# A change to a kernel

A Trainium2 kernel in raw Bass. Each change is traced through the code before it is run; then its result is given, and at the end why.

## The inputs

From the reference program:

~~~python
D_MODEL = 1024
BATCH = 1
SEQ = 512
DEPTH = 1
HEAD_DIM = 128
HEADS_PER_GROUP = 4
ATTN_GROUPS = ((128, 1), (512, 4), (2048, 16))
N_ATTN_GROUPS = len(ATTN_GROUPS)
ATTN_HEADS = HEADS_PER_GROUP * N_ATTN_GROUPS
ATTN_QK_WIDTH = ATTN_HEADS * HEAD_DIM
ATTN_OUT_WIDTH = HEADS_PER_GROUP * HEAD_DIM
BLOCK = 128
ROPE_THETA = 500000.0
ROPE_DIM = HEAD_DIM // 4
SSM_WIDTH = 512
SSM_GROUP = 16
SSM_GROUPS = SSM_WIDTH // SSM_GROUP
SSM_STATE = 64
DT_MIN = 0.001
DT_MAX = 0.1
D_FF = -(-8 * D_MODEL // (3 * 256)) * 256
PLE_DIM = 256
EPS = 1e-6
IN_WIDTH = 3 * ATTN_QK_WIDTH + SSM_WIDTH + 2 * D_MODEL
D_RNN = 1280
RNN_BLOCK = 64
N_RNN_BLOCKS = D_RNN // RNN_BLOCK
CONV_WIDTH = 4
LRU_C = 8.0
N_HEADS_MLA = 16
QK_NOPE = 64
QK_ROPE = 32
V_HEAD = 64
Q_LORA = 384
KV_LORA = 256
ROPE_THETA_2 = 10000.0
Q_BLOCK = 128
D_FF_2 = 2816
FFN_CONV = 3
D_IN = D_RNN + Q_LORA + KV_LORA + QK_ROPE + 2 * D_MODEL
_drawn_inputs = setup_inputs
def setup_inputs(seed=0):
    out = dict(first_inputs(seed))
    for name, value in second_inputs(seed + 1).items():
        if name != "x":
            out[name + "_2"] = value
    return out
def setup_inputs(seed=0):
    import zlib
    import numpy as np
    out = dict(_drawn_inputs(seed))
    spreads = {}
    factors = {'g_mix': 4.196,
     'a_re': 64.0,
     'a_im': 3.316,
     'log_dt': 3.399,
     'b_re': 4.681,
     'b_im': 4.644,
     'c_re': 4.599,
     'c_im': 4.662,
     'b_ada_2': 3.9,
     'norm1_g_2': 8.0,
     'conv_b_2': 7.179,
     'b_gate_a_2': 64.0,
     'b_gate_x_2': 59.294,
     'q_norm_g_2': 8.0,
     'w_uq_2': 2.888,
     'kv_norm_g_2': 8.0,
     'norm2_g_2': 8.0,
     'ffn_conv_b_2': 34.467,
     'final_g_2': 7.57}
    for name, (base, spread) in spreads.items():
        noise = np.random.default_rng([zlib.crc32(name.encode()), seed]).standard_normal(out[name].shape)
        drawn = base * np.exp(spread * noise) if base else spread * noise
        out[name] = __import__('jax').numpy.asarray(drawn.astype(out[name].dtype))
    for name, factor in factors.items():
        out[name] = (out[name] * factor).astype(out[name].dtype)
    return out
~~~

## The kernel

This version passes the check below. Parts that the changes do not touch are left out, as marked.

~~~python
import math
from contextlib import ExitStack
import numpy as np
import concourse.bass as bass
from concourse import mybir
F32 = mybir.dt.float32
F32R = mybir.dt.float32r
BF16 = mybir.dt.bfloat16
I32 = mybir.dt.int32
ALU = mybir.AluOpType
ACT = mybir.ActivationFunctionType
AX = mybir.AxisListType.X
ADD, SUB, MUL, MAX, MIN = ALU.add, ALU.subtract, ALU.mult, ALU.max, ALU.min
T = 512
CB = 8
W = CB * 128
NRAW, NHL = 4, 3
NTILE = 80
NCHUNK = 286
# ... lines 20 to 25 left out
SMALL = [("g_mix", 8), ("g_ffn", 8), ("g_final", 8), ("n1", 8), ("n2", 8), ("gf2", 8), ("b_ada", 48),
         ("convw", 40), ("convb", 10), ("ba", 10), ("bx", 10), ("lru", 10), ("qg", 3), ("kg", 2),
         ("fcw", 132), ("fcb", 44), ("dskip", 4), ("are", 16), ("aim", 16), ("ldt", 16),
# ... lines 29 to 32 left out
    SOFF[_n] = _o
    _o += _w
NSMALL = _o
HALF, S_N1, S_N2, S_GF = 94, 32, 40, 48
ST_M, ST_D, ST_1, ST_2, ST_R1, ST_R12, ST_V2, ST_K, ST_Q, ST_N3, ST_F, ST_SP, ST_MM, ST_MD = (
# ... lines 38 to 54 stand in the diff
class Counts:
    def __init__(self, nc, ctx):
        self.nc, self.ctx = nc, ctx
        self.sems, self.total, self.value, self.known = {}, {}, {}, None
    def sem(self, kind):
# ... lines 60 to 63 left out
    def sig(self, kind, *key, by=1):
        name = SHARED.get(kind, kind)
        n = self.total.get(name, 0) + by
        self.total[name] = n
        if (kind,) + key in self.value:
            raise ValueError(f"{kind} {key} twice")
        self.value[(kind,) + key] = n
        return self.sem(kind), by
    def at(self, kind, *key):
        if self.known is None:
            return self.sem(kind), 1
        return self.sem(kind), self.known[(kind,) + key]
# ... lines 76 to 83 left out
X_RAW = range(51, 59)
XG, RBS = [(22, 23), (24, 25), (26, 27), (28, 29), (67, 68), (69, 70), (71, 72), (73, 74)], 66
N1 = [(2 * k, 2 * k + 1) for k in range(8)]
U = range(16, 20)
# ... lines 88 to 93 left out
QT, KT, VT, VN, PT_, PR = (51, 54), (52, 55), (53, 56), (57, 58), (61, 62), (59, 60)
# ... lines 95 to 113 left out
QL, KL = [(49, 50), (30, 31), (72, 73)], [(32, 33), (47, 48)]
# ... lines 115 to 132 left out
def program(nc, blocks, wst, xT, pT, small, consts, pos1, pos2, cT, wadaT, bcmp, ccmp, gblk, spare, spare2, us, ys, out):
    ctx = ExitStack()
    with ctx:
        def sb(name, shape, dt=F32):
            return ctx.enter_context(nc.sbuf_tensor(name, shape, dt))
        raw = sb("raw", [128, NRAW * W])
        whi = sb("whi", [128, NHL * W], F32R)
        wlo = sb("wlo", [128, NHL * W], F32R)
        sm = sb("sm", [128, NSMALL])
        ident = sb("ident", [128, 128])
# ... lines 143 to 145 left out
        mod = sb("mod", [128, 48])
# ... lines 147 to 156 left out
        B = [ctx.enter_context(nc.psum_tensor(f"bank{i}", [128, 512], F32))[:, :] for i in range(8)]
        counts = Counts(nc, ctx)
        sig, at = counts.sig, counts.at
        def now(kind):
            return counts.sem(kind), counts.total[kind]
        def F(i, n=1):
            return tf[i] if n == 1 else wide[i]
        def R(i):
            return tr[i]
        def col(name, i=0, n=1):
            return sm[:, SOFF[name] + i:SOFF[name] + i + n]
        def half(ap, c):
            return ap[:, 256 * c:256 * c + 256].rearrange("p (i c) -> p i c", i=16)
        first, done = {}, {}
        def made(name, m):
            return at("blk", done[name, m])
        def chunk_at(name, m):
            return first.get((name, m), 0) // CB
        def on_pool(c):
            return first.get(("uq", 0), 10 ** 6) // CB <= c <= first.get(("pm", 2), 0) // CB
        def lo_at(c):
            return at("log" if on_pool(c) else "lov", c)
        m_prev, m_diag, m_blk = 0, 128, 256
        def prob(h, n):
            o = 1280 * (h % 2) + (1152, 896, 512, 0)[n]
            return wide[PM][:, o:o + (n + 1) * 128]
        def tensor(e):
            count = [0]
            def blk(name, k, m, bank, hi, lo, start, stop):
# ... lines 186 to 192 stand in the diff
                done[name, m] = n
                o = c % NHL * W + n % CB * 128
                e.matmul(bank, whi[:, o:o + 128], hi, start=start, stop=False)
                e.matmul(bank, whi[:, o:o + 128], lo, start=False, stop=False)
                e.matmul(bank, wlo[:, o:o + 128], hi, start=False, stop=stop).then_inc(*sig("blk", n))
            def proj(name, m, bank, ops, ks=None, k0=0, need=None):
                for k in range(len(ops)) if ks is None else ks:
                    if need:
                        e.wait_ge(*at("oplo", need, k))
                    hi, lo = ops[k]
                    blk(name, k0 + k, m, bank, R(hi), R(lo), k == 0, k == len(ops) - 1)
            def proj2(a, ma, ba, b, mb, bb, ops, need, k0=0):
                for k in range(len(ops)):
                    proj(a, ma, ba, ops, [k], k0, need)
                    proj(b, mb, bb, ops, [k], k0)
# ... lines 208 to 218 left out
            def total3(name, tmp, bank):
                e.wait_ge(*at("sq", name, 7))
                for j in range(4):
                    ins = e.matmul(bank[:, j:j + 1], F(tmp)[:, j * 128:(j + 1) * 128], ones[:, 0:1], start=False, stop=True,
                                   skip_group_check=True)
                ins.then_inc(*sig("tot", name))
            def busy(bank, n):
                for _ in range(n):
                    e.matmul(bank[:, 128:256], ones[:, :], ones[:, :], start=True, stop=True)
            def spread(name, dg, bank):
                e.wait_ge(*at("dg", name))
                e.matmul(bank, ones[:, :], F(dg), start=True, stop=True).then_inc(*sig("rb", name))
            def turn(bank, tile, n, kind, *key):
                for c in range(n):
# ... lines 233 to 247 stand in the diff
                if a < 12:
                    return at(("q_sb", "k_sb", "v_sb")[part], a)
                return at("gate", s - 36)
            def score(b, part):
                h, g = b // 3, b % 3
                q, k = F(QT[b % 2]), F(KT[b % 2])
                bank = B[2 + part]
                if part == 0:
                    e.wait_ge(*at("ropek", b))
                    if b == 0:
                        e.wait_ge(*at("masks"))
                    else:
                        e.wait_ge(*at("o_sb", b - 1))
                elif b >= 3:
                    e.wait_ge(*at("pt1", b - 3))
                if g == 0:
                    parts = [[(0, 0, 128, m_diag), (1, 128, 256, m_prev)], [(2, 0, 256, m_prev), (3, 256, 256, m_prev)]][part]
                else:
                    parts = [(n, n * 128, 128, m_diag if g == 1 else m_blk) for n in range(4)]
                for n, o, w, mo in parts:
                    k0 = (n - 1) * 128 if w == 256 else n * 128
                    e.matmul(bank[:, o:o + w], q[:, n * 128:(n + 1) * 128], k[:, k0:k0 + w], start=True, stop=False)
                    ins = e.matmul(bank[:, o:o + w], identb[:, :], maskb[:, mo:mo + w], start=False, stop=True)
                ins.then_inc(*sig("sc", b, part))
            def values(b):
                g = b % 3
                e.wait_ge(*at("pt1" if g == 0 else "pt0", b))
                vn, p0, p1 = F(VN[b % 2]), F(PT_[0]), F(PT_[1])
                for n in range(4):
                    if g:
                        src, keys = p0[:, n * 128:(n + 1) * 128], [n]
                    elif n < 2:
                        src, keys = p0[:, n * 128:(2 * n + 1) * 128], [0] if n == 0 else [0, 1]
                    else:
                        src, keys = p1[:, (n - 2) * 256:(n - 1) * 256], [n - 1, n]
# ... lines 283 to 286 left out
            def ssm_turn(j):
                e.wait_ge(*at("bl", j))
                if j:
                    e.wait_ge(*at("ssm_t", j - 1))
                for c in range(2):
                    turn(B[5 + c], BL[c], 4, "bTp", j, c)
            def ssm_direct(j):
                e.wait_ge(*at("cp", j))
                e.wait_ge(*at("brep", j, 1))
                if j:
                    e.wait_ge(*at("y4", j - 1))
# ... lines 298 to 303 left out
            def ssm_b(j):
                e.wait_ge(*at("bT", j, 1))
# ... lines 306 to 311 left out
            def ssm_c(j):
                e.wait_ge(*at("T", j, 3))
                e.wait_ge(*at("state", j))
# ... lines 315 to 320 left out
            def rows(kind, g):
                bank = B[2 + g]
                if kind:
                    e.wait_ge(*at("rows_sb", 0, g))
# ... lines 325 to 331 left out
            def share(h):
                if h == 0:
                    e.wait_ge(*at("wts"))
                    e.wait_ge(*at("sel_r"))
# ... lines 336 to 339 left out
            for a in range(17):
                b = a - 1
                att = 0 <= b < 12
# ... lines 343 to 345 left out
                for part in range(3):
                    s = 3 * a + part
                    m = part * 12 + a % 3 * 4 + a // 3 if a < 12 else 40 + s - 36
                    if a == 0 and part < 2:
                        if part == 0:
                            proj2("in", 0, B[0], "in", 12, B[1], N1, "n1")
# ... lines 352 to 358 stand in the diff
                    if att and part == 2 and b % 3 == 0:
                        e.wait_ge(*at("p", b, 1))
# ... lines 361 to 372 stand in the diff
                    if part == 1 and phase == 1:
                        ssm_direct(j)
                    if part == 1 and att:
                        e.wait_ge(*at("vn", b))
                        e.wait_ge(*at("p", b, 0))
                        turn(B[4], PR[0], 3 if b % 3 == 0 else 4, "ptr0", b)
                    if part == 2:
                        if att:
# ... lines 381 to 385 left out
                    if a == 13 and part < 2:
# ... lines 387 to 414 left out
            for hf in range(2):
# ... lines 416 to 422 left out
                for k in range(11):
                    if k == 0:
                        ba, bb = bank("h_fd", hf, 0), bank("h_fd", hf, 1)
                    e.wait_ge(*at("oplo", "fa", 11 * hf + k))
# ... lines 427 to 471 left out
            for hf in range(2):
                bs = [bank("uv_a" if j % 2 else "uv_v", hf, j) for j in range(4)]
                for k in range(2):
# ... lines 475 to 484 left out
                    hi, lo = KL[k]
# ... lines 486 to 659 left out
            for hf in range(2):
# ... lines 661 to 669 left out
                for k in range(11):
                    e.wait_ge(*at("oplo", "ua", 11 * hf + k))
# ... lines 672 to 681 left out
        def scalar(e):
            ready = [0]
            def prep(b):
                for c in range(ready[0], min(b // CB + 3, NCHUNK)):
                    e.wait_ge(*at("w%d" % (c % NRAW), c))
                    if c >= NHL:
                        e.wait_ge(*at("blk", CB * (c - NHL + 1) - 1))
                    e.activation(whi[:, c % NHL * W:(c % NHL + 1) * W], raw[:, c % NRAW * W:(c % NRAW + 1) * W],
                                 ACT.Copy).then_inc(*sig("hi", c))
                    ready[0] = c + 1
            def start_of(name, m):
                prep(first.get((name, m), 0))
            def square(name, k, src, acc, tmp, scale=1.0):
                if k > 2:
                    e.wait_ge(*at("acc", name, k - 2))
# ... lines 697 to 726 stand in the diff
            e.activation(F(RC1), F(44), ACT.Sin).then_inc(*sig("cos", 1))
            def exps(b, part):
                g = b % 3
                h = b // 3
                if g:
                    parts = [(n, n * 128, 128) for n in range(4)]
                else:
                    parts = [[(0, 0, 128), (1, 128, 256)], [(2, 0, 256), (3, 256, 256)]][part]
                e.wait_ge(*at("neg", b, part))
                for n, o, w in parts:
                    c = ST_D + g * 16 + n * 4 + h
                    ins = e.activation(F(PR[part])[:, o:o + w], B[2 + part][:, o:o + w], ACT.Exp, scale=SCALE,
                                       bias=scl[:, 4 * (b % 2) + n:4 * (b % 2) + n + 1], accum_out=stat[:, c:c + 1])
                ins.then_inc(*sig("p", b, part))
            def gate(j):
                e.wait_ge(*made("in", 40 + j))
                e.activation(F(GATE[j]), B[j % 2], ACT.Copy if j < 7 else ACT.Sigmoid).then_inc(*sig("gate", j))
            def rows(kind, g):
                e.wait_ge(*at("rows", kind, g))
                d = DIL[g]
                src = B[2 + g][0:4, :]
                src = src if d == 1 else src.rearrange("p (r l) -> p l r", r=d)
                e.activation(nat(F(ROWS[kind][g])[0:4, :], d), src, ACT.Copy).then_inc(*sig("rows_sb", kind, g))
# ... lines 750 to 752 left out
            def ssm_b(j):
                for c in range(2):
                    e.wait_ge(*at("bTp", j, c))
                    e.activation(F(BT[c]), B[5 + c], ACT.Copy).then_inc(*sig("bT", j, c))
            def ssm_again(j):
                e.wait_ge(*at("bl", j))
                for c in range(2):
                    src = F(BL[c]).rearrange("p (k r c) -> p k r c", k=4, r=4)[:, :, 0:1, :].to_broadcast([128, 4, 4, 32])
                    e.activation(F(BREP[c]).rearrange("p (k r c) -> p k r c", k=4, r=4), src, ACT.Copy).then_inc(
                        *sig("brep", j, c))
            def ssm_direct(j):
                e.wait_ge(*at("direct", j))
                t, b7 = (x.rearrange("p (k c) -> p k c", k=4) for x in (F(TT), B[7]))
                for r in range(4):
                    rs, o = slice(32 * r, 32 * r + 32), 32 * (3 - r)
                    e.activation(t[rs, :, o:128], b7[rs, :, 0:128 - o], ACT.Copy).then_inc(*sig("T", j, r))
            def ssm_y(j):
                e.wait_ge(*at("c", j))
                e.activation(F(Y4), B[7], ACT.Copy).then_inc(*sig("y4", j))
            for a in range(17):
                b = a - 1
                att = 0 <= b < 12
# ... lines 775 to 782 left out
                if 2 <= a <= 13:
                    d = DIL[(a - 2) % 3]
                    e.wait_ge(*at("pv", a - 2))
                    src = B[2] if d == 1 else B[2].rearrange("p (r l) -> p l r", r=d)
                    e.activation(nat(F(O[(a - 2) % 3][(a - 2) // 3]), d), src, ACT.Copy).then_inc(*sig("o_sb", a - 2))
                if 1 <= a <= 12:
                    d = DIL[b % 3]
                    e.wait_ge(*made("in", 24 + b % 3 * 4 + b // 3))
                    e.activation(perm(F(VT[b % 2]), d), nat(B[(3 * b + 2) % 2], d), ACT.Copy).then_inc(*sig("v_sb", b))
# ... lines 792 to 795 left out
                if a == 14:
                    for g in range(3):
                        e.wait_ge(*at("rel", g))
# ... lines 799 to 801 left out
                if a < 12:
                    d = DIL[a % 3]
                    start_of("in", 12 + m0)
                    e.wait_ge(*made("in", m0))
                    if a:
                        e.wait_ge(*at("ropek", a - 1))
                    e.activation(F(RN)[0:32, :], B[3 * a % 2][0:32, :], ACT.Copy).then_inc(*sig("qn", a))
                    e.activation(perm(F(QT[a % 2]), d), nat(B[3 * a % 2], d), ACT.Copy).then_inc(*sig("q_sb", a))
# ... lines 810 to 1114 left out
            for m in range(8):
                if m >= 2:
                    start_of("pm", m)
                e.wait_ge(*at("gmla", m))
# ... lines 1119 to 1132 left out
            for k in range(8):
                e.wait_ge(*at("w", "n3", k))
                e.activation(R(N1[k][0]), F(CU[k % 3]), ACT.Identity, bias=mod[:, 24 + k:25 + k]).then_inc(*sig("ophi", "n3", k))
            prep(first.get(("up", 0), 0) + 8)
            p = 0
            for hf in range(2):
                for m in range(11 * hf, 11 * hf + 11):
# ... lines 1140 to 1144 left out
                    e.wait_ge(*made("up", m))
                    if m >= 3:
                        e.wait_ge(*at("oplo", "ua", m - 3))
                    e.activation(F(CG[m % 3]), B[p % 4], ACT.Identity, bias=col("fcb", m), scale=col("fcw", 88 + m)).then_inc(
# ... lines 1149 to 1153 left out
                    e.wait_ge(*made("up", 22 + m))
                    e.activation(F(CU[m % 3]), B[(p + 1) % 4], ACT.Identity, bias=col("fcb", 22 + m),
                                 scale=col("fcw", 110 + m)).then_inc(*sig("cv1", m))
# ... lines 1157 to 1169 left out
        def vector(e):
            ready = [0]
            def prep(b):
                for c in range(ready[0], min(b // CB + 3, NCHUNK)):
                    ready[0] = c + 1
                    if not on_pool(c):
                        h = c % NHL * W
                        e.wait_ge(*at("hi", c))
                        e.tensor_tensor(wlo[:, h:h + W], raw[:, c % NRAW * W:(c % NRAW + 1) * W], whi[:, h:h + W].bitcast(F32),
                                        SUB).then_inc(*sig("lov", c))
            def start_of(name, m):
                prep(first.get((name, m), 0))
            def then(ins):
                ins.then_inc(*sig("dve", counts.total.get("dve", 0)))
                e.wait_ge(*now("dve"))
            def add_up(name, k, acc, tmp):
# ... lines 1186 to 1188 left out
                e.tensor_tensor(F(acc), F(acc), F(tmp[k % 2]), ADD).then_inc(*sig("acc", name, k))
            def variance(name, bank, width, so):
                e.wait_ge(*at("tot", name))
                e.tensor_scalar(stat[:, so:so + 4], bank[:, 0:4], 1.0 / width, 1e-6, MUL, ADD).then_inc(*sig("var", name))
            def diagonal(name, so, tile):
                e.wait_ge(*at("rstd", name))
                e.tensor_tensor(F(tile).rearrange("p (j c) -> p j c", j=4), ident[:, :].unsqueeze(1).to_broadcast([128, 4, 128]),
                                stat[:, so:so + 4].unsqueeze(2).to_broadcast([128, 4, 128]), MUL).then_inc(*sig("dg", name))
# ... lines 1197 to 1203 stand in the diff
                        e.wait_ge(*at("oplo", name, k - 3))
                    if k < n:
                        e.scalar_tensor_tensor(out=F(w[k % len(w)]), in0=F(src[k]), scalar=g(k), in1=rb, op0=MUL,
# ... lines 1207 to 1214 stand in the diff
                        e.wait_ge(*at("oplo", name, k - 3))
                    if k < 8:
                        e.scalar_tensor_tensor(out=F(w[k % 3]), in0=F(HS[k]), scalar=scl[:, so + k:so + k + 1], in1=rb, op0=MUL,
                                               op1=MUL).then_inc(*sig("w", name, k))
                    if k:
                        hi, lo = ops[k - 1]
                        e.wait_ge(*at("ophi", name, k - 1))
                        e.scalar_tensor_tensor(out=R(lo), in0=F(w[(k - 1) % 3]), scalar=mod[:, sh + k - 1:sh + k],
                                               in1=R(hi).bitcast(F32), op0=ADD, op1=SUB).then_inc(*sig("oplo", name, k - 1))
            def sincos(kind, src, tmp):
                then(e.tensor_scalar(tmp, src, 1.0 / (2 * math.pi), MAGIC, MUL, ADD))
                then(e.tensor_scalar(tmp, tmp, MAGIC, None, SUB))
                for c in (TWO_PI_1, TWO_PI_2, TWO_PI_3):
                    then(e.scalar_tensor_tensor(out=src, in0=tmp, scalar=-c, in1=src, op0=MUL, op1=ADD))
                e.tensor_scalar(src, src, PI_IN, -PI_IN, MIN, MAX).then_inc(*sig(kind, 0))
                e.wait_ge(*at(kind, 0))
                then(e.tensor_scalar(tmp, src, HALF_PI, 2 * math.pi, ALU.is_gt, MUL))
                then(e.scalar_tensor_tensor(out=tmp, in0=src, scalar=HALF_PI, in1=tmp, op0=ADD, op1=SUB))
                e.tensor_scalar(tmp, tmp, PI_IN, -PI_IN, MIN, MAX).then_inc(*sig(kind, 1))
            e.memset(ones[:, :], 1.0).then_inc(*sig("ones"))
            e.memset(scl[:, HALF:HALF + 1], -0.5).then_inc(*sig("half"))
            pv = [F(PP)[:, 16 * i:16 * i + 16] for i in range(32)]
# ... lines 1237 to 1276 stand in the diff
            then(e.tensor_scalar(F(RS1), F(RS1), col("sg1"), None, MUL))
            def decay():
                then(e.tensor_tensor(x_, are, dt, MUL))
                then(e.tensor_scalar(x_, x_, 1.0 / 256, None, MUL))
                then(e.tensor_scalar(e_, x_, 1.0 / 720, 1.0 / 120, MUL, ADD))
# ... lines 1282 to 1285 left out
                for _ in range(8):
# ... lines 1287 to 1318 left out
            def step_powers():
# ... lines 1320 to 1335 left out
                e.tensor_scalar(F(CCP)[:, 256:512], F(CCP)[:, 256:512], -1.0, None, MUL).then_inc(*sig("lam"))
            def rope(a):
                d = DIL[a % 3]
                n, w = F(RN)[0:64, :], F(RW2)[0:64, :]
                e.wait_ge(*at("k_sb", a))
# ... lines 1341 to 1349 left out
            def top(b, part):
                h, g = b // 3, b % 3
                bank = B[2 + part]
                e.wait_ge(*at("sc", b, part))
                if g:
                    then(e.tensor_reduce(stat[:, ST_M + g * 16 + h:ST_M + g * 16 + 16:4], bank.rearrange("p (n c) -> p n c", n=4),
                                         AX, MAX))
                    n0, n1 = 0, 4
                else:
                    n0, n1 = 2 * part, 2 * part + 2
# ... lines 1360 to 1376 left out
                    e.tensor_tensor(F(W2), B[5], F(EI), MUL).then_inc(*sig("ssm_t", j))
# ... lines 1378 to 1380 left out
            def ssm_scan(j):
                e.tensor_tensor_scan(F(W1), F(DEC), F(GR), 0.0, MUL, ADD)
                e.tensor_tensor_scan(F(W2), F(DEC), F(GI), 0.0, MUL, ADD).then_inc(*sig("scan", j))
            def ssm_y(j):
                e.wait_ge(*at("yj%d" % j, 3))
                e.scalar_tensor_tensor(out=F(YJ[j]), in0=F(U[j]), scalar=col("dskip", j), in1=F(YJ[j]), op0=MUL, op1=ADD).then_inc(
                    *sig("yt", j))
            def relative():
                m0, m1, m2 = (F(s)[0:4, :] for s in ROWS[0])
                mx = F(MX)[0:4, :]
                e.wait_ge(*at("rows_sb", 1, 2))
                then(e.tensor_tensor(mx, m0, m1, MAX))
                then(e.tensor_tensor(mx, mx, m2, MAX))
                for g in range(3):
                    s = F(ROWS[0][g])[0:4, :]
                    e.tensor_tensor(s, s, mx, SUB).then_inc(*sig("rel", g))
            def weights():
# ... lines 1398 to 1410 left out
                e.wait_ge(*at("share0"))
# ... lines 1412 to 1416 left out
                ins.then_inc(*sig("wts"))
# ... lines 1418 to 1425 left out
            for a in range(17):
                b = a - 1
                att = 0 <= b < 12
# ... lines 1429 to 1453 left out
                if att and b % 3 == 0:
# ... lines 1455 to 1464 left out
                    combine(1)
                if a == 16:
                    low("at", 2, F(O[0][2]), *AT[2])
                if a < 12:
# ... lines 1469 to 1476 stand in the diff
                if phase == 1:
                    ssm_scan(j)
                if a == 15:
                    combine(2)
                    low("at", 0, F(O[0][0]), *AT[0])
                if a == 16:
                    low("at", 3, F(O[0][3]), *AT[3])
                    for y in range(4):
                        low("y", y, F(U[y]), *Y_OP[y])
            prep(first.get(("in", 55), 0))
            prep(first.get(("ap", 0), 0) + 8)
            for m in range(8):
# ... lines 1489 to 1491 left out
                e.wait_ge(*made("ap", m))
                e.tensor_tensor(F(GATE[m]), F(GATE[m]), B[m % 4], MUL).then_inc(*sig("ap", m))
            for m in range(8):
# ... lines 1495 to 1500 left out
                e.wait_ge(*made("ga", m))
# ... lines 1502 to 1509 left out
            for m in range(8):
# ... lines 1511 to 1513 left out
                e.wait_ge(*made("out", m))
# ... lines 1515 to 1531 left out
            def table3():
# ... lines 1533 to 1538 left out
                e.tensor_tensor(a_, a_, lru, MIN).then_inc(*sig("lru_a"))
# ... lines 1540 to 1562 left out
                e.scalar_tensor_tensor(out=scl[:, S_N1:S_N1 + 8], in0=mod[:, 8:16], scalar=1.0, in1=col("n1", 0, 8), op0=ADD, op1=MUL)
# ... lines 1564 to 1831 left out
            for hf in range(2):
# ... lines 1833 to 1851 left out
                for m in range(8):
# ... lines 1853 to 1856 left out
                    e.wait_ge(*made("dn", (hf, m)))
# ... lines 1858 to 1862 left out
            e.wait_ge(*at("rb", "fin"))
            for k in range(8):
                e.scalar_tensor_tensor(out=F(HS[k]), in0=F(HS[k]), scalar=col("gf2", k), in1=B[7], op0=MUL, op1=MUL).then_inc(
                    *sig("fin", k))
        def gpsimd(e):
            ready = [0]
            def prep(b):
                for c in range(ready[0], min(b // CB + 3, NCHUNK)):
                    ready[0] = c + 1
                    if on_pool(c):
                        h = c % NHL * W
                        e.wait_ge(*at("hi", c))
                        e.tensor_tensor(wlo[:, h:h + W], raw[:, c % NRAW * W:(c % NRAW + 1) * W], whi[:, h:h + W].bitcast(F32),
                                        SUB).then_inc(*sig("log", c))
            def start_of(name, m):
                prep(first.get((name, m), 0))
            def root(name, so):
                e.wait_ge(*at("var", name))
                st = stat[:, so:so + 4]
                e.tensor_tensor(st, st, scl[:, HALF:HALF + 1].to_broadcast([128, 4]), ALU.pow).then_inc(*sig("rstd", name))
            def then(ins):
                ins.then_inc(*sig("pool", counts.total.get("pool", 0)))
                e.wait_ge(*now("pool"))
# ... lines 1886 to 1889 left out
            e.memset(F(CP, 3)[:, 0:1280], 0.0).then_inc(*sig("bz"))
# ... lines 1891 to 1894 left out
            def square():
# ... lines 1896 to 1898 left out
                e.tensor_tensor(cur_r, u1, u2, SUB)
                then(e.tensor_tensor(cur_i, nxt, nxt, ADD))
            def powers(R_, I_, bits):
                e.memset(R_[:, :, 0:1], 1.0)
                then(e.memset(I_[:, :, 0:1], 0.0))
                for b in range(bits):
# ... lines 1905 to 1908 left out
                    ci = cur_i.unsqueeze(2).to_broadcast([128, 16, n])
                    e.tensor_tensor(w1, R_[:, :, 0:n], cr, MUL)
                    then(e.tensor_tensor(w2, I_[:, :, 0:n], ci, MUL))
                    then(e.tensor_tensor(R_[:, :, n:2 * n], w1, w2, SUB))
                    e.tensor_tensor(w1, R_[:, :, 0:n], ci, MUL)
# ... lines 1914 to 1919 stand in the diff
            then(e.tensor_copy(cur_i, sn))
# ... lines 1921 to 1928 stand in the diff
            def product(j, n0, n, src, dst, conjugate):
                pairs = slice(4 * j, 4 * j + 4)
                t = [F(SW[x // 2])[:, 256 * (x % 2):256 * (x % 2) + 64 * n].rearrange("p (k n c) -> p k n c", k=4, n=n)
                     for x in range(4)]
                l_re, l_im = (x[:, n0:n0 + n, pairs].rearrange("p n k -> p k n").unsqueeze(3).to_broadcast([128, 4, n, 16])
                              for x in lam)
                s_re, s_im = (x[:, pairs, :].unsqueeze(2).to_broadcast([128, 4, n, 16]) for x in src)
# ... lines 1936 to 1939 left out
                for hf in range(2):
                    rs, o = slice(64 * hf, 64 * hf + 64), 16 * hf
                    d_re, d_im = (x[rs, :, n0:n0 + n, o:o + 16] for x in dst)
                    e.tensor_tensor(d_re, t[0][rs], t[1][rs], ADD if conjugate else SUB)
# ... lines 1944 to 1947 left out
            def ssm_bl(j):
                dst = [F(x).rearrange("p (k n c) -> p k n c", k=4, n=4) for x in BL]
                if j == 0:
                    e.wait_ge(*at("lam"))
                    e.wait_ge(*at("bz"))
                else:
                    e.wait_ge(*at("bTp", j - 1, 1))
                    e.wait_ge(*at("brep", j - 1, 1))
# ... lines 1956 to 1959 left out
                product(j, 1, 3, bb, dst, False).then_inc(*sig("bl", j))
                e.wait_ge(*at("bl", j))
            def ssm_cp(j):
                dst = [F(CP, 3)[:, 640 * c:640 * c + 640].rearrange("p (k n c) -> p k n c", k=4, n=5) for c in range(2)]
                src = [half(F(CCP), 0), half(F(CCP), 1)]
                e.wait_ge(*at("rot", j))
# ... lines 1966 to 1971 left out
                product(j, 1, 4, src, dst, True).then_inc(*sig("cp", j))
                e.wait_ge(*at("cp", j))
            def ssm_out(j):
# ... lines 1975 to 1980 left out
                else:
                    e.wait_ge(*at("y4", j - 1))
                    e.wait_ge(*at("ysd", j - 1))
                e.wait_ge(*at("scan", j))
# ... lines 1985 to 1989 left out
                e.tensor_tensor(h2, w3, w2, ADD).then_inc(*sig("state", j))
            def rotation(j):
# ... lines 1992 to 2011 left out
                e.memset(scl[:, 17:18], 0.0).then_inc(*sig("rot", j))
            ssm_bl(0)
            for j in range(4):
                if j:
                    ssm_bl(j)
                    ssm_out(j - 1)
                    e.wait_ge(*at("state", j - 1))
                rotation(j)
                ssm_cp(j)
            e.wait_ge(*at("brep", 3, 1))
# ... lines 2022 to 2024 left out
            e.memset(R(SHARE[2])[0:64, :].bitcast(F32), 0.0).then_inc(*sig("share0"))
# ... lines 2026 to 2035 left out
            e.tensor_tensor(stat[:, ST_R1:ST_R1 + 4], stat[:, ST_R1:ST_R1 + 4], scl[:, HALF:HALF + 1].to_broadcast([128, 4]),
                            ALU.pow).then_inc(*sig("rstd", "r1"))
            prep(first.get(("in2", 0), 0) + 8)
            for m in range(2, 24):
                start_of("in2", m)
                if 3 <= m <= 12:
                    i = m - 3
                    e.wait_ge(*at("lru_i", i))
                    e.tensor_tensor(F(XX[i]), F(XX[i]), F(XC[i]), MUL).then_inc(*sig("lru_ix", i))
# ... lines 2045 to 2047 left out
                if m in (18, 19):
                    for i in range(5 * (m - 18), 5 * (m - 17)):
                        e.wait_ge(*at("lru_b", i))
                        e.wait_ge(*at("lru_q", i))
                        e.tensor_tensor(F(XX[i]), F(XX[i]), F(XC[i]), MUL).then_inc(*sig("lru_x", i))
            prep(first.get(("out2", 0), 0))
            prep(first.get(("up", 0), 0))
            root("n3", ST_N3)
            prep(CB * NCHUNK)
            root("fin", ST_F)
        def sync(e):
            ready = [0]
            def chunks(n):
                for c in range(ready[0], min(n, NCHUNK)):
                    ready[0] = c + 1
                    if c >= NRAW:
                        e.wait_ge(*lo_at(c - NRAW))
                    e.dma_start(raw[:, c % NRAW * W:(c % NRAW + 1) * W], wst[c]).then_inc(*sig("w%d" % (c % NRAW), c, by=16))
# ... lines 2066 to 2074 stand in the diff
            chunks(4)
            e.dma_start(F(43).bitcast(I32), pos1[:, :]).then_inc(*sig("pos1", by=16))
            chunks(5)
            e.dma_start(F(64), consts[:, 0:512]).then_inc(*sig("cst", by=16))
            e.dma_start(F(45), bcmp[:, :]).then_inc(*sig("bcmp", by=16))
            e.dma_start(F(CCP), ccmp[:, :]).then_inc(*sig("ccmp", by=16))
            def load_u(j):
                e.wait_ge(*at("us%d" % j))
                if j:
                    e.wait_ge(*at("c", j - 1))
                src = us[j].rearrange("(k q) (r c) -> q k r c", k=4, r=4)
# ... lines 2086 to 2092 stand in the diff
            until("in", 25)
            e.wait_ge(*at("sin", 1))
            load_u(0)
            for j in range(4):
                if j == 3:
                    until("in", 43)
                    e.wait_ge(*at("sc", 11, 0))
                    e.dma_start(F(SELP)[0:64, :], consts[0:64, 640:1152]).then_inc(*sig("selp", by=16))
                until("in", (3 * j + 6) % 3 * 4 + (3 * j + 6) // 3 if j < 2 else 40 + 9 * (j - 2))
                e.wait_ge(*at("y4", j))
                e.dma_start(ys[j], F(Y4)).then_inc(*sig("ysd", j, by=16))
# ... lines 2104 to 2107 left out
                src = ys[j].rearrange("(i q) (k c) -> q i k c", i=4, k=4)
                for k in range(4):
                    e.dma_start(dst[32 * k:32 * k + 32], src[:, :, k, :]).then_inc(*sig("yj%d" % j, k, by=16))
            until("ap", 7)
            for k in range(2):
                e.dma_start(F(P_RAW[k]), pT[k]).then_inc(*sig("pT%d" % k, by=16))
            for k in range(8):
                e.dma_start(F(HS[k]), xT[k]).then_inc(*sig("h%d" % k, 0, by=16))
            until("pp", 0)
            e.wait_ge(*made("ga", 7))
            e.dma_start(F(POS2).bitcast(I32), pos2[:, :]).then_inc(*sig("pos2", by=16))
            until("pp", 7)
            e.wait_ge(*at("rb", "n2"))
            e.dma_start(F(CR, 2), cT[:, :]).then_inc(*sig("cT", by=16))
            for m in range(48):
# ... lines 2123 to 2131 left out
                e.dma_start(F(WADA[m % 3], 2), wadaT[m]).then_inc(*sig("wa%d" % (m % 3), m, by=16))
            until("pg", 1)
            e.wait_ge(*made("fd", (1, 7)))
            for i in range(5):
                e.dma_start(F(GW[i]), gblk[i]).then_inc(*sig("gw", i, by=16))
            for k in range(8):
                until("in2", 3 + k)
                e.wait_ge(*at("x2", k))
                e.dma_start(spare[k], F(HS[k])).then_inc(*sig("h%d" % k, 1, by=16))
            for m in range(8):
# ... lines 2142 to 2144 left out
                e.dma_start(spare2[m], F(GRNN[m])).then_inc(*sig("sp%d" % m, 0, by=16))
            until("uq", 8)
            for m in range(5):
                e.wait_ge(*at("sp%d" % m, 0))
                e.dma_start(F(GR2[m]), spare2[m]).then_inc(*sig("sp%d" % m, 1, by=16))
            until("pm", 2)
            e.wait_ge(*at("msc", 15, 0))
            for m in range(5, 8):
                e.wait_ge(*at("sp%d" % m, 0))
                e.dma_start(F(GR2[m]), spare2[m]).then_inc(*sig("sp%d" % m, 1, by=16))
            e.wait_ge(*at("mpv", 15, 3))
            for k in range(8):
                e.wait_ge(*at("h%d" % k, 1))
                e.dma_start(F(HS[k]), spare[k]).then_inc(*sig("h%d" % k, 2, by=16))
            chunks(NCHUNK)
            for k in range(8):
                e.wait_ge(*at("fin", k))
                e.dma_start(out[k], F(HS[k])).then_inc(*sig("io%d" % k, 1, by=16))
# ... lines 2163 to 2165 left out
        for engine in (tensor, scalar, vector, gpsimd, sync):
            engine(dry)
        counts.start()
        with nc.Block() as block:
            @block.tensor
            def _(e):
                tensor(e)
            @block.scalar
            def _(e):
                scalar(e)
            @block.vector
            def _(e):
                vector(e)
            @block.gpsimd
            def _(e):
                gpsimd(e)
            @block.sync
            def _(e):
# ... lines 2184 to 2187 left out
def lay_out(x):
# ... lines 2189 to 2192 left out
    parts = dict(
        g_mix=columns(x["g_mix"], 8), g_ffn=columns(x["g_ffn"], 8), g_final=columns(x["g_final"], 8),
        n1=columns(x["norm1_g_2"], 8), n2=columns(x["norm2_g_2"], 8), gf2=columns(x["final_g_2"], 8),
# ... lines 2196 to 2219 left out
    for c, (bn, cn) in enumerate((("b_re", "c_re"), ("b_im", "c_im"))):
        for g in range(32):
            i, half = g // 2, g % 2
# ... lines 2223 to 2257 left out
def kernel(**inputs):
# ... lines 2259 to 2264 left out
    wst = nc.dram_tensor("wst", (NCHUNK, 128, CB * 128), F32, kind="ExternalInput").ap()
# ... lines 2266 to 2268 left out
    us = nc.dram_tensor("us", (4, 128, T), F32, kind="Internal").ap()
    ys = nc.dram_tensor("ys", (4, 128, T), F32, kind="Internal").ap()
    blocks = []
    program(nc, blocks, wst, spare=spare, spare2=spare2, us=us, ys=ys, out=out, **args)
# ... lines 2273 to 2276 left out
~~~

## The check

Each version is built for the chip and then run in the instruction-level simulator with its race detector on. The run must end, and the outputs must be finite and agree with the reference within bounds. A version can fail by a data race, a semaphore race, a deadlock, NaN or inf, wrong values, a read of memory that it has not written, or a refusal by the build. The simulator fills memory that was never written with NaN and refuses most reads of bytes that still belong to an earlier tile.

## Change 1, to the kernel above

~~~diff
--- before.py
+++ after.py
@@ -38,17 +38,17 @@
     0, 48, 96, 100, 104, 108, 112, 116, 120, 124, 128, 132, 202, 218)
 SHARED = {}
 for _sem, _kinds in {
-        "copied": "rb_sb bT ple lat grnn uv_a gmla rows_sb sel_r vn T y4 brep qn q_sb kn k_sb v_sb",
+        "copied": "hi_a u_raw rb_sb bT ple lat grnn uv_a gmla rows_sb sel_r vn T y4 brep qn q_sb kn k_sb v_sb",
         "sigmoids": "gate gsig gb_s pg_s lru_r lru_i grnn_s gmla_s",
         "tables": "dt sin cos lru_z cr gelu rex",
         "lru_act": "lru_t lru_e lru_q",
-        "angles": "ang ang1 ang2 rel wts lru_a mod pow bpad masks",
+        "angles": "lo_a ang ang1 ang2 rel wts lru_a mod pow bpad masks",
         "residual": "h_out h_fd h_pg h_o2 h_dn x2 fin",
         "gated": "ap ga_ev mg fu_ev pr_ev mg2_ev mg2 ua",
         "lru_dve": "lru_m lru_b lru_h conv krsh kr_set",
-        "ssm_pool": "rot bz bl cp state pow share0", "lru_pool": "lru_ix lru_x",
+        "ssm_pool": "u rot bz bl cp state pow share0", "lru_pool": "lru_ix lru_x",
         "roped": "ropes ropeq ropek",
-        "ssm_dve": "ssm_t scan yt lam u",
+        "ssm_dve": "ssm_t scan yt lam",
         "turned": "bTp vtr ptr0 ptr1 rows"}.items():
     for _kind in _kinds.split():
         SHARED[_kind] = _sem
@@ -186,7 +186,9 @@
                 n = count[0]
                 count[0] += 1
                 c = n // CB
-                if n % CB == 0:
+                if n == 0:
+                    e.wait_ge(*at("lo_a"))
+                elif n % CB == 0 or n == 4:
                     e.wait_ge(*lo_at(c))
                 blocks[n:n + 1] = [(name, k, m[1] if type(m) is tuple else m)]
                 first.setdefault((name, m), n)
@@ -233,15 +235,15 @@
                     ins = e.transpose(bank[:, c * 128:(c + 1) * 128], F(tile)[:, c * 128:(c + 1) * 128], ident[:, :])
                 ins.then_inc(*sig(kind, *key))
             e.wait_ge(*at("ones"))
-            for _ in range(9):
+            for _ in range(24):
                 e.matmul(B[7][:, 0:128], ones[:, :], ones[:, :], start=True, stop=True)
             for k in range(8):
                 e.wait_ge(*at("oplo", "xg", k))
                 for j in range(4):
                     proj("in", 36 + j, B[4 + j], XG, [k])
-                if k == 4:
+                if k == 5:
                     total("n1", 59, B[2])
-                if k == 5:
+                if k == 6:
                     spread("n1", 60, B[3])
             def free_a(s):
                 a, part = s // 3, s % 3
@@ -352,7 +354,7 @@
                         continue
                     e.wait_ge(*free_a(s - 2))
                     proj("in", m, B[s % 2], N1, range(4))
-                    if att and part == 0:
+                    if att and part == 0 and b:
                         score(b, 0)
                     if att and part == 1 and b % 3 == 0:
                         score(b, 1)
@@ -361,12 +363,14 @@
                         turn(B[3], PR[1], 4, "ptr1", b)
                     proj("in", m, B[s % 2], N1, range(4, 8))
                     if part == 0:
+                        if b == 0:
+                            score(0, 0)
                         if att:
                             e.wait_ge(*at("v_sb", b))
                             if b:
                                 e.wait_ge(*at("pt0", b - 1))
                             else:
-                                e.wait_ge(*at("u", 3))
+                                e.wait_ge(*at("u_raw", 3))
                             turn(B[4], VT[b % 2], 4, "vtr", b)
                     if part == 1 and phase == 0:
                         ssm_turn(j)
@@ -697,30 +701,44 @@
                 e.activation(F(acc if k == 0 else tmp[k % 2]), src, ACT.Square, scale=scale).then_inc(*sig("sq", name, k))
             e.wait_ge(*at("small"))
             e.activation(F(PP)[:, 0:16], col("ldt", 0, 16), ACT.Exp).then_inc(*sig("dt"))
-            prep(-2 * CB)
+            e.wait_ge(*at("sp0", "w"))
+            e.activation(whi[:, 0:512], raw[:, 0:512], ACT.Copy).then_inc(*sig("hi_a"))
             for k in range(9):
                 if k < 8:
                     e.wait_ge(*at("io%d" % k, 0))
                     e.activation(R(XG[k][0]), F(X_RAW[k]), ACT.Copy, scale=col("g_mix", k)).then_inc(*sig("ophi", "xg", k))
-                if k == 1:
+                if k == 0:
+                    e.wait_ge(*at("w0", 0))
+                    e.activation(whi[:, 512:W], raw[:, 512:W], ACT.Copy).then_inc(*sig("hi", 0))
+                    ready[0] = 1
+                if k == 3:
                     e.wait_ge(*at("ang", 0))
                     e.activation(F(PP)[:, 80:96], F(PP)[:, 48:64], ACT.Sin).then_inc(*sig("sin", 0))
                     e.wait_ge(*at("ang", 1))
                     e.activation(F(PP)[:, 96:112], F(PP)[:, 64:80], ACT.Sin).then_inc(*sig("cos", 0))
-                if k in (2, 4):
+                if k in (2, 4, 6):
                     prep(4 * k - 2 * CB)
                 if k:
                     square("n1", k - 1, F(X_RAW[k - 1]), 59, (60, 61))
-            prep(CB)
+            prep(3 * CB)
             def halves(name, n, w, ops):
                 for k in range(n):
                     e.wait_ge(*at("w", name, k))
                     e.activation(R(ops[k][0]), F(w[k % len(w)]), ACT.Copy).then_inc(*sig("ophi", name, k))
-                    if name == "n1" and k in (1, 5):
-                        prep((k // 4 + 2) * CB)
+                    if name == "n1":
+                        if k in (1, 3, 4, 6):
+                            u_raw((0, 0, None, 1, 2, None, 3)[k])
+                        elif k in (2, 5):
+                            prep((k // 3 + 4) * CB)
+            def u_raw(j):
+                e.wait_ge(*made("in", 36 + j))
+                e.activation(F(U[j]).rearrange("p (r c) -> p c r", r=4), B[4 + j].rearrange("p (c r) -> p c r", r=4),
+                             ACT.Copy).then_inc(*sig("u_raw", j))
             halves("n1", 8, (62, 63, 65), N1)
-            e.activation(F(RBS), B[3], ACT.Copy).then_inc(*sig("rb_sb"))
-            prep(4 * CB)
+            e.wait_ge(*at("oplo", "n1", 7))
+            e.activation(F(RBS).rearrange("p (r c) -> p c r", r=4), B[3].rearrange("p (c r) -> p c r", r=4),
+                         ACT.Copy).then_inc(*sig("rb_sb"))
+            prep(first.get(("in", 24), 0))
             e.wait_ge(*at("ang1", 0))
             e.activation(F(RS1), F(43), ACT.Sin).then_inc(*sig("sin", 1))
             e.wait_ge(*at("ang1", 1))
@@ -1197,7 +1215,7 @@
             def low(name, k, src, hi, lo):
                 e.wait_ge(*at("ophi", name, k))
                 e.tensor_tensor(R(lo), src, R(hi).bitcast(F32), SUB).then_inc(*sig("oplo", name, k))
-            def scaled(name, n, src, g, rb, w, ops):
+            def scaled(name, n, src, g, rb, w, ops, ahead=()):
                 e.wait_ge(*at("rb", name))
                 for k in range(n + 1):
                     if 3 <= k < n:
@@ -1207,8 +1225,8 @@
                                                op1=MUL).then_inc(*sig("w", name, k))
                     if k:
                         low(name, k - 1, F(w[(k - 1) % len(w)]), *ops[k - 1])
-                    if name == "n1" and k in (2, 6):
-                        prep((k // 4 + 2) * CB)
+                    if k in ahead:
+                        prep((ahead.index(k) + 4) * CB)
             def modulated(name, rb, w, ops, so, sh):
                 for k in range(9):
                     if 3 <= k < 8:
@@ -1237,40 +1255,39 @@
             dt, x_, e_, ang, tmp, sn, cs, mag, bre, bim, nr, den, zre, zim, u1, u2, _, _, nxt_r, nxt_i, mag4 = pv[:21]
             lam = [F(HIGH)[:, 256 + 80 * c:336 + 80 * c].rearrange("p (n i) -> p n i", n=5) for c in range(2)]
             are, aim = col("are", 0, 16), col("aim", 0, 16)
-            e.wait_ge(*at("dt"))
-            then(e.tensor_tensor(ang, aim, dt, MUL))
-            sincos("ang", ang, tmp)
-            prep(-2 * CB)
+            e.wait_ge(*at("hi_a"))
+            e.tensor_tensor(wlo[:, 0:512], raw[:, 0:512], whi[:, 0:512].bitcast(F32), SUB).then_inc(*sig("lo_a"))
             for k in range(8):
                 hi, lo = XG[k]
                 e.wait_ge(*at("ophi", "xg", k))
                 e.scalar_tensor_tensor(out=R(lo), in0=F(X_RAW[k]), scalar=col("g_mix", k), in1=R(hi).bitcast(F32), op0=MUL,
                                        op1=SUB).then_inc(*sig("oplo", "xg", k))
-                if k in (2, 4):
+                if k == 0:
+                    e.wait_ge(*at("hi", 0))
+                    e.tensor_tensor(wlo[:, 512:W], raw[:, 512:W], whi[:, 512:W].bitcast(F32), SUB).then_inc(*sig("lov", 0))
+                    ready[0] = 1
+                if k == 1:
+                    e.wait_ge(*at("dt"))
+                    then(e.tensor_tensor(ang, aim, dt, MUL))
+                    sincos("ang", ang, tmp)
+                if k in (2, 4, 6):
                     prep(4 * k - 2 * CB)
                 if k >= 2:
                     add_up("n1", k - 1, 59, (60, 61))
             add_up("n1", 7, 59, (60, 61))
-            prep(CB)
+            prep(2 * CB)
             variance("n1", B[2], 1024, ST_1)
-            e.wait_ge(*at("ident"))
-            diagonal("n1", ST_1, 60)
-            scaled("n1", 8, X_RAW, lambda k: col("g_mix", k), B[3], (62, 63, 65), N1)
             e.wait_ge(*at("pos1"))
             then(e.tensor_copy(F(RS1), F(43).bitcast(I32)))
             then(e.tensor_scalar(F(43), F(RS1), col("if1"), None, MUL))
+            e.wait_ge(*at("ident"))
+            diagonal("n1", ST_1, 60)
+            prep(3 * CB)
+            scaled("n1", 8, X_RAW, lambda k: col("g_mix", k), B[3], (62, 63, 65), N1, (3, 6))
             sincos("ang1", F(43), F(44))
             e.wait_ge(*at("cst"))
             e.tensor_copy(identb[:, :], F(64)[:, 0:128])
             e.tensor_copy(maskb[:, :], F(64)[:, 128:512]).then_inc(*sig("masks"))
-            def u_out(j):
-                e.wait_ge(*made("in", 36 + j))
-                if j == 0:
-                    e.wait_ge(*at("rb_sb"))
-                e.tensor_tensor(F(U[j]).rearrange("p (r c) -> p c r", r=4), B[4 + j].rearrange("p (c r) -> p c r", r=4),
-                                F(RBS).rearrange("p (c r) -> p c r", r=4), MUL).then_inc(*sig("u", j))
-            u_out(0)
-            u_out(1)
             start_of("in", 24)
             e.wait_ge(*at("sin", 1))
             e.wait_ge(*at("cos", 1))
@@ -1469,8 +1486,6 @@
                     start_of("in", 24 + m0)
                     rope(a)
                     if a == 0:
-                        u_out(2)
-                        u_out(3)
                         decay()
                 else:
                     start_of("in", 42 + 3 * (a - 12))
@@ -1914,6 +1929,8 @@
                     then(e.tensor_tensor(w2, I_[:, :, 0:n], cr, MUL))
                     e.tensor_tensor(I_[:, :, n:2 * n], w1, w2, ADD)
                     square()
+            e.wait_ge(*at("half"))
+            root("n1", ST_1)
             e.wait_ge(*at("sin", 0))
             e.wait_ge(*at("cos", 0))
             e.tensor_copy(cur_r, cs)
@@ -1921,8 +1938,10 @@
             square()
             square()
             powers(lr, li, 4)
-            e.wait_ge(*at("half"))
-            root("n1", ST_1)
+            e.wait_ge(*at("rb_sb"))
+            for j in range(4):
+                e.wait_ge(*at("u_raw", j))
+                e.tensor_tensor(F(U[j]), F(U[j]), F(RBS), MUL).then_inc(*sig("u", j))
             powers(hr, hi_, 3)
             lam = [F(HIGH)[:, 256 + 80 * c:336 + 80 * c].rearrange("p (n i) -> p n i", n=5) for c in range(2)]
             bb = [half(F(BB), 0), half(F(BB), 1)]
@@ -2066,9 +2085,12 @@
             def until(name, m):
                 chunks(chunk_at(name, m) + 6)
             e.dma_start(sm[:, :], small[:, :]).then_inc(*sig("small", by=16))
-            chunks(1)
+            e.dma_start(raw[:, 0:512], wst[0][:, 0:512]).then_inc(*sig("sp0", "w", by=16))
             for k in range(8):
                 e.dma_start(F(X_RAW[k]), xT[k]).then_inc(*sig("io%d" % k, 0, by=16))
+                if k == 0:
+                    e.dma_start(raw[:, 512:W], wst[0][:, 512:W]).then_inc(*sig("w0", 0, by=16))
+                    ready[0] = 1
                 if k in (2, 4):
                     chunks(k // 2 + 1)
             e.dma_start(ident[:, :], consts[:, 0:128]).then_inc(*sig("ident", by=16))
@@ -2086,7 +2108,7 @@
                 for r in range(4):
                     e.dma_start(F(U4)[32 * r:32 * r + 32, :].rearrange("q (k c) -> q k c", k=4), src[:, :, 3 - r, :]).then_inc(
                         *sig("u4", j, r, by=16))
-            until("in", 0)
+            until("in", 24)
             for j in range(4):
                 e.wait_ge(*at("u", j))
                 e.dma_start(us[j], F(U[j])).then_inc(*sig("us%d" % j, by=16))
~~~

### Trace

1. Hunks in order.
   - SHARED: `hi_a u_raw` join "copied", `lo_a` joins "angles", and `u` moves from "ssm_dve" to "ssm_pool".
   - tensor `blk`: block 0 waits `lo_a`, block 4 waits `lov` 0.
   - tensor start: 24 warm-up matmuls into B[7]; `total` moves to k=5 (B[2]) and `spread` to k=6 (B[3]).
   - `score(0,0)` moves after the second half of the projection, and `turn(B[4])` waits `u_raw` 3.
   - scalar: chunk 0 is split into halves, Sin moves to k=3, preps change, `u_raw` copies B[4..7] to U, and RBS is written permuted after `oplo n1 7`.
   - vector: `lo_a`, sincos at k=1, changed preps, pos1 work earlier, `ahead`, and `u_out` removed.
   - gpsimd: `root("n1")` earlier, multiplication of U by RBS added.
   - sync: chunk 0 in two DMAs (`sp0 "w"`, `w0 0`), and `until("in", 24)`.

2. Shared semaphores. Do two engines increment one of them? The scalar engine signals `hi_a`, `u_raw` and `rb_sb`; vector signals `lo_a` and `ang`; gpsimd signals `u`, beside `bz`, `bl` and `cp`. Totals follow each engine's own program order. `sp0` gets 16 from "w" at the start and its next 16 from `spare2`, issued after most of the weight stream; `hi_a` waited for the first. No wait is ambiguous.

3. Chunk 0. `raw[:, 0:512]` holds blocks 0 to 3, because `o = n % CB * 128`. Block 0 waits `lo_a`, which waits `hi_a`, which waits `sp0 "w"`. Blocks 0..3 are k=0, j=0..3. Block 4 (offset 512) waits `lov` 0, signalled after `wlo[:, 512:W]`, which waits `hi` 0 and so `w0 0`. Chunk 4 reuses raw slot 0 after `lo_at(0)`; that vector instruction follows `lo_a`, so both halves have been read. `ready[0] = 1` on three engines keeps chunk 0 from being repeated. Covered.

4. Preps in the xg loops. b = 4k-16 gives limits 2, 3, 4 at k = 2, 4, 6, hence chunks 1, 2, 3. Scalar chunk 3 waits `blk` 8*(3-3+1)-1 = 7, which is k=1, j=3; it needs `oplo xg 1` and `lov` 0, both earlier on vector. Vector at k=6 waits `hi` 3 after `ophi` 6, and scalar's `prep` at k=6 comes before its `square` 5, which waits only `acc` 3. Sin at k=3 waits `ang`, made by vector at k=1 after `dt`. No cycle here.

5. Middle phase. Scalar `prep(3*CB)` does chunks 4 and 5, waiting blocks 15 and 23. Block 23 is k=5, j=3, issued before `total`. Sync issues chunk 4 after `lov` 0 and chunk 5 after `lov` 1. Vector does chunk 4, then `variance`, then pos1, then `diagonal`. `diagonal` waits `rstd`: could gpsimd be held up there? `root("n1", ST_1)` now precedes the `sin`, `cos` and `rb_sb` waits, so it needs only `half` and `var`. Vector chunk 5 follows, then `rb n1` from `spread` after k=6. Blocks 24..27 use chunk 3, ready at vector's k=6.

6. Inside `scaled` and `halves`. Vector k=3 writes w3, does `low` 2, then chunk 6 (limit 32/8+3 = 7). Scalar at k=2 does chunk 6 and waits block 31, the last xg block; that needs nothing later than `oplo xg 7`. Scalar k=1, 3, 4, 6 call `u_raw` 0, 1, 2, 3, waiting blocks 28..31. Scalar k=5 does chunk 7 and waits block 39, `proj2` k=3, needing `oplo n1 3`, signalled at vector k=4. Vector k=6 writes w6, does `low` 5 (needs `ophi` 5, issued before scalar's prep), then waits `hi` 7. Scalar k=6 needs w6, already written. Progress continues.

7. Afterwards. Scalar waits `oplo n1 7`, writes RBS, then preps 48/8+3 = 9, so chunk 8 waits block 47. That is `proj2` k=7 and needs `oplo n1 7`. Vector signals `ang1` before `start_of("in", 24)`, and scalar waits for it after its prep, so neither blocks the other. Sync `until("in", 24)`: block 48 is chunk 6, limit 12, and the last wait is `lov` 7, already reached in `scaled`. Then it waits `u` 0..3 from gpsimd, which needs `rb_sb` and `u_raw`. The chain ends.

8. Are the U values the same? Formerly U[r,c] = B[c,r]*RBS[c,r]. Now `u_raw` writes U[r,c] = B[c,r], RBS is stored in the same permuted order, and gpsimd multiplies flat. The product is equal. Its operands are SBUF tiles; the Trainium skill's PSUM page bars GpSimd from PSUM, and none is used. The us store waits `u`. Other readers of tile 66 are not printed.

9. PSUM. Could ACT reading B[3] meet vector's `scaled` reads, a collision by the PSUM page? `oplo n1 7` comes after the last `w` on vector. Could PE overwrite B[3] early? The first use is `score(0, 1)`, with no wait of its own. It follows `score(0,0)`, which waits `ropek` 0; rope waits `k_sb` 0, signalled by scalar after `rb_sb`. `turn(B[4])` waits `u_raw` 3. `ssm_turn` into B[5], B[6] waits `bl`, which gpsimd signals after all four `u`, hence after `u_raw`.

10. `score(0,0)` later: s=3 uses blocks 56..63, all of chunk 7, whose `lov` is already done. The second half cannot wait on vector's `top(0,0)`.

11. Early RS1 write. The tile number is left out. It holds the converted position only until `F(43)` is scaled, and `then` waits for that, so a later use of the tile would lose nothing. Reads of XG up to k=5 precede `tot`; the old code likewise had no wait on k=6 or 7 before this write.

12. Moving `root` drops an ordering: `rstd n1` no longer implies that gpsimd has finished `powers(lr, li, 4)`. Does vector's `decay` or `step_powers` depend on that? `powers(hr, hi_, 3)` already ran after root with the same scratch, so scratch sharing needed another wait. Whether `decay` overwrites `sn` or `cs`, or `step_powers` reads `lr`, is in left-out lines.

13. Weighing: the printed lines show no cycle, and each new access has an order. The riskiest is scalar's read of B[3] into RBS, closed by `e.wait_ge(*at("oplo", "n1", 7))` before it and by `k_sb` behind it. The remaining doubt is a race in the left-out `decay` lines. The forecast is a pass.

Verdict before the run: it passes the check (chance of passing: 83 in 100).

### Result

The version passed the check. It also gave the right result on a Trainium2 chip.

## Why change 1 passed

A near version failed with a data race:

~~~text
PsumBankConflict: PSUM bank conflict (core 0): Activation READ(bank3) and the earlier DVE READ(bank3) both use PSUM bank 3, partitions 0-31, and nothing orders them: the earlier instruction is DVE instruction #40 and engine Activation is only synchronized with DVE instructions through #39.
[cut]
~~~

From that version to this one:

~~~diff
--- before.py
+++ after.py
@@ -727,8 +727,5 @@
                     e.activation(R(ops[k][0]), F(w[k % len(w)]), ACT.Copy).then_inc(*sig("ophi", name, k))
                     if name == "n1":
-                        if k == 0:
-                            e.activation(F(RBS).rearrange("p (r c) -> p c r", r=4), B[3].rearrange("p (c r) -> p c r", r=4),
-                                         ACT.Copy).then_inc(*sig("rb_sb"))
-                        elif k in (1, 3, 4, 6):
+                        if k in (1, 3, 4, 6):
                             u_raw((0, 0, None, 1, 2, None, 3)[k])
                         elif k in (2, 5):
@@ -738,6 +735,8 @@
                 e.activation(F(U[j]).rearrange("p (r c) -> p c r", r=4), B[4 + j].rearrange("p (c r) -> p c r", r=4),
                              ACT.Copy).then_inc(*sig("u_raw", j))
-            e.wait_ge(*at("rb", "n1"))
             halves("n1", 8, (62, 63, 65), N1)
+            e.wait_ge(*at("oplo", "n1", 7))
+            e.activation(F(RBS).rearrange("p (r c) -> p c r", r=4), B[3].rearrange("p (c r) -> p c r", r=4),
+                         ACT.Copy).then_inc(*sig("rb_sb"))
             prep(first.get(("in", 24), 0))
             e.wait_ge(*at("ang1", 0))
@@ -1933,8 +1932,4 @@
             e.wait_ge(*at("half"))
             root("n1", ST_1)
-            e.wait_ge(*at("rb_sb"))
-            for j in range(4):
-                e.wait_ge(*at("u_raw", j))
-                e.tensor_tensor(F(U[j]), F(U[j]), F(RBS), MUL).then_inc(*sig("u", j))
             e.wait_ge(*at("sin", 0))
             e.wait_ge(*at("cos", 0))
@@ -1944,4 +1939,8 @@
             square()
             powers(lr, li, 4)
+            e.wait_ge(*at("rb_sb"))
+            for j in range(4):
+                e.wait_ge(*at("u_raw", j))
+                e.tensor_tensor(F(U[j]), F(U[j]), F(RBS), MUL).then_inc(*sig("u", j))
             powers(hr, hi_, 3)
             lam = [F(HIGH)[:, 256 + 80 * c:336 + 80 * c].rearrange("p (n i) -> p n i", n=5) for c in range(2)]
@@ -2110,5 +2109,5 @@
                     e.dma_start(F(U4)[32 * r:32 * r + 32, :].rearrange("q (k c) -> q k c", k=4), src[:, :, 3 - r, :]).then_inc(
                         *sig("u4", j, r, by=16))
-            until("in", 0)
+            until("in", 24)
             for j in range(4):
                 e.wait_ge(*at("u", j))
~~~

The fragile place is the scalar engine's copy of `B[3]` into `RBS`. `scaled("n1", ...)` on the vector engine also reads `B[3]`, as `rb`, in its `scalar_tensor_tensor` for each k from 0 to 7.

The near version ran the copy at `k == 0` of `halves`, behind `e.wait_ge(*at("rb", "n1"))` and `w` 0. `rb` says only that the bank is filled; the later `scaled` reads were still to come. Its message reports exactly that pair of kinds, Activation READ and DVE READ on bank 3, ordered only through DVE #39. It does not name the lines; #40 is likely one of those `scaled` reads.

Here the copy stands after `halves("n1", 8, (62, 63, 65), N1)`, whose last trip waits `w` 7, signalled by the last `scaled` read. `e.wait_ge(*at("oplo", "n1", 7))` follows: `low` 7 waits `ophi` 7, which comes after that same `w` 7. Either wait orders the copy behind all eight reads, and the kernel before the change was protected by the same `halves` placement.

The rule comes from the PSUM page and the message: two engines may not touch one bank and quadrant at once, reads against reads included. On a chip that would be `PSUM_COLLISION`; no chip run of the near version is shown.

The trace in hindsight. Step 9 decided it, with step 13: the `B[3]` copy was picked as the riskiest access and its order found. For the order in front of the copy step 13 credits `oplo` alone; `halves` already waits `w` 7.

Step 6 is false at block 31 "needs nothing later than `oplo xg 7`". Blocks 28 to 31 follow `spread` at k == 6, which waits `dg` for n1, signalled after the `xg` loop. It does no harm, since vector signals `dg` before `scaled`.

Step 12 rested on left-out lines of `decay` and `step_powers`, and step 11 on the unprinted number of `RS1`. The simulator pass reports no race there for this program, and the chip run gave the right result.

To carry over. When a copy out of a PSUM bank moves earlier or to another engine, check that it is ordered against every other engine's reads of that bank and quadrant, not just behind the matmul that filled it.
